# A change to a kernel

A Trainium2 kernel in Tile. Each change is traced through the code before it is run; then its result is given, and at the end why.

## The inputs

From the reference program:

~~~python
D_MODEL = 1024
BATCH = 1
SEQ = 256
DEPTH = 2
GRID_W = 64
CTX_LEN = 256
EPS = 1e-6
N_BRANCH = 3
M_HEADS = 4
M_DH = 128
M_WIDTH = M_HEADS * M_DH
M_CHUNK = 128
M_CONV = 3
M_FGATE_BIAS_LO = 3.0
M_FGATE_BIAS_HI = 6.0
A_HEADS = 8
A_NOPE = 64
A_ROPE = 32
A_VDIM = 64
A_QRANK = 384
A_KVRANK = 256
A_WIDTH = A_HEADS * A_VDIM
ATT_SCALE = (A_NOPE + A_ROPE) ** -0.5
Q_BLOCK = 128
ROPE_THETA = 10000.0
G_GROUPS = 4
G_CHUNK = 128
G_WIDTH = 512
G_DG = G_WIDTH // G_GROUPS
N_GROUPS = 4
EXP_PER_GROUP = 4
N_EXPERTS = N_GROUPS * EXP_PER_GROUP
TOP_K = 2
D_EXPERT = 512
IN_SPLIT = (M_WIDTH, M_WIDTH, M_WIDTH, M_WIDTH, 4 * M_HEADS, A_QRANK, A_KVRANK, A_ROPE,
            G_WIDTH, G_WIDTH, D_MODEL, D_MODEL, D_MODEL)
D_IN = sum(IN_SPLIT)
kernel_name = 'hybrid_mlstm_mla_gmlp_hmoe_diffusion_block'
~~~

The reference program's inputs, by name, type and shape:

~~~text
x: float32 [1, 256, 1024]
c: float32 [1, 1024]
ctx: float32 [1, 256, 1024]
c_ctx: float32 [1024]
w_ada: float32 [2, 1024, 6144]
b_ada: float32 [2, 6144]
norm1: float32 [2, 1024]
norm2: float32 [2, 1024]
final_norm: float32 [1024]
w_in: float32 [2, 1024, 6832]
m_conv: float32 [2, 3, 1024]
m_gate_b: float32 [2, 16]
m_norm: float32 [2, 512]
a_qnorm: float32 [2, 384]
a_wuq: float32 [2, 384, 768]
a_kvnorm: float32 [2, 256]
a_wukv: float32 [2, 256, 1024]
g_ws: float32 [2, 4, 128, 128]
g_bs: float32 [2, 4, 128]
g_vnorm: float32 [2, 512]
w_pa: float32 [2, 512, 1024]
w_pb: float32 [2, 512, 1024]
w_pc: float32 [2, 512, 1024]
w_out: float32 [2, 1024, 1024]
r_group: float32 [2, 1024, 4]
r_group_b: float32 [2, 4]
r_expert: float32 [2, 1024, 16]
r_expert_b: float32 [2, 16]
e_w1: float32 [2, 16, 1024, 512]
e_w3: float32 [2, 16, 1024, 512]
e_w2: float32 [2, 16, 512, 1024]
~~~

## The kernel

This version passes the check below. Parts that the changes do not touch are left out, as marked.

~~~python
from contextlib import ExitStack
import numpy as np
import concourse.bass as bass
import concourse.tile as tile
from concourse import mybir
from concourse.bass import ds
from concourse.masks import make_identity
from concourse._compat import with_exitstack
F32 = mybir.dt.float32
F32R = mybir.dt.float32r
BF16 = mybir.dt.bfloat16
I32 = mybir.dt.int32
AF = mybir.ActivationFunctionType
ALU = mybir.AluOpType
AX = mybir.AxisListType
PSUM = bass.MemoryType.PSUM
DRAM = bass.MemoryType.DRAM
P = 128
D = 1024
KT = 8
TC = 256
T = 512
EPS = 1e-6
NE = 16
DE = 512
NH = 4
AH = 8
ASC = 96 ** -0.5
BIG = float(2 ** 20)
SEGS = ((0, 0, TC), (1, TC, T))
C_BADA, C_N1, C_N2, C_CONV, C_QN, C_KVN, C_MN, C_GVN, C_MGB, C_FN, NVEC = 0, 48, 56, 64, 88, 91, 93, 97, 101, 102, 110
O_MQ, O_MK, O_MV, O_MO, O_MG, O_AQ, O_AKV, O_AKR, O_GU, O_GV, O_BRA, O_BRB, O_BRC = (
    0, 512, 1024, 1536, 2048, 2064, 2448, 2704, 2736, 3248, 3760, 4784, 5808)
PRE0 = 20
HMIX = 3
POOL0 = 0
DVEPT = 1
AHEAD0 = 0
LATE = 2
LATER = 16
TAIL = 4
START1 = 8
WHO0 = "00010011"
WHO1 = "00100000"
POST0 = 20
PRE1 = 18
FIRST0 = ["b2"]*4+["a"]*4
RING0 = ["h"]*8+["w"]*2+["wa"]*2
FIRST1 = []
RING1 = ["h","h","h","h","w","wa","a","a","a"]
YSPLIT = 32
PK = 2
START0 = 18
WHO = "1212101210121222"
TAGS = dict(a=9, w=2, wa=2, wh=2, wl=2, h=8, t2=4, e1=2, e2=2, cz=2, b2=6, ad=1)
SMALL = dict(r8=2, rt=2, gkr=1, mx=4, ars=4, ge=2, dn=2, oh=9, A=2, eq=2, eqm=2, tb=2)
class Ctx:
    def t(self, shape, dt, tag, name=None):
        return self.sb.tile(shape, dt, name=name or tag, tag=tag, bufs=TAGS[tag])
    def s(self, shape, dt, tag, name=None):
        return self.sp.tile(shape, dt, name=name or tag, tag=tag, bufs=SMALL.get(tag, 1))
    def mm(self):
        return self.pm.tile([P, 512], F32, name="mm", tag="mm")
    def bank(self, shape, name):
        return self.ps.tile(shape, F32, name=name, tag="sm")
def preload(g, after, func):
    with g.tc.issue_after(after.ins):
        g.nc.scalar.preload_act_table(func)
def mm3(nc, ps, lh, ll, rh, rl, first, last):
    nc.tensor.matmul(ps, lh, rh, start=first, stop=False)
    nc.tensor.matmul(ps, lh, rl, start=False, stop=False)
    return nc.tensor.matmul(ps, ll, rh, start=False, stop=last)
ROWS = dict(a=4, b2=1, cz=1, t2=1, e2=1)
def unit_rows(tag):
    return ROWS.get(tag, 2)
def split_from(g, hi, lo, src, eng=None):
    g.nc.scalar.activation(hi, src, AF.Copy)
    (eng or g.nc.vector).tensor_tensor(lo, src, hi.bitcast(F32), op=ALU.subtract)
class Pipe:
    def __init__(self, g, tags, look, hl_tags):
        self.g, self.tags, self.look, self.hl_tags = g, tags, look, hl_tags
        self.units, self.items, self.raws, self.ready = [], [], [], []
        self.pos = self.hl_i = self.pool = self.ahead = 0
    def add(self, key, parts, kt, nk, kind=""):
        tag = self.tags(len(self.units))
        nk = min(unit_rows(tag), nk)
        u = len(self.units)
        self.units.append((tag, [p[kt * P:(kt + nk) * P] for p in parts], nk))
        step = 2 if kind != "raw" else nk
        for o in range(0, nk, step):
            self.items.append((key, kt + o, min(step, nk - o), u, o, kind))
        return nk
    def add_matrix(self, key, parts, K, kind=""):
        kt = 0
        while kt < K:
            kt += self.add(key, parts, kt, K - kt, kind)
    def load(self, n):
        g = self.g
        while len(self.raws) < min(n, len(self.units)):
            tag, parts, nk = self.units[len(self.raws)]
            raw = g.t([P, unit_rows(tag), 512], F32, tag, "wraw")
            off = 0
            for src in parts:
                w = src.shape[-1]
                g.nc.sync.dma_start(raw[:, 0:nk, off:off + w], src.rearrange("(k p) f -> p k f", p=P))
                off += w
            self.raws.append((raw, off))
    def fill(self, n):
        g = self.g
        while len(self.ready) < min(n, len(self.items)):
            _, _, nk, u, o, kind = self.items[len(self.ready)]
            self.load(u + 1 + self.ahead)
            raw, w = self.raws[u]
            if kind == "raw":
                self.ready.append(raw)
                continue
            if self.hl_tags[self.hl_i % len(self.hl_tags)] == "a":
                t = g.t([P, 2, 2, 512], F32R, "a", "whl")
                hi, lo = t[:, 0], t[:, 1]
            else:
                hi, lo = g.t([P, 2, 512], F32R, "wh", "whi"), g.t([P, 2, 512], F32R, "wl", "wlo")
            self.hl_i += 1
            if kind == "kv":
                for kk in range(nk):
                    split_from(g, hi[:, kk, :].rearrange("p (s h c) -> p h s c", s=2, c=64),
                               lo[:, kk, :].rearrange("p (s h c) -> p h s c", s=2, c=64),
                               raw[:, o + kk, :].rearrange("p (h s c) -> p h s c", s=2, c=64))
            else:
                eng = g.nc.gpsimd if self.pool and self.hl_i % self.pool == 0 else None
                split_from(g, hi[:, 0:nk, 0:w], lo[:, 0:nk, 0:w], raw[:, o:o + nk, 0:w], eng)
            self.ready.append((hi, lo))
    def peek(self):
        return self.items[self.pos][0]
    def next(self, key):
        self.fill(self.pos + 1 + self.look)
        k, kt, nk = self.items[self.pos][0:3]
        assert k == key, (k, key)
        r = self.ready[self.pos]
        self.ready[self.pos] = None
        self.pos += 1
        return kt, nk, r
    def matrix(self, key, K):
        kt = 0
        while kt < K:
            k0, nk, r = self.next(key)
            assert k0 == kt
            yield kt, nk, r
            kt += nk
            if self.g.ticking:
                tick(self.g)
            early(self.g)
def sweep(nk, n, last):
    return [(kk, c) for c in range(n) for kk in range(nk)] if last else [(kk, c) for kk in range(nk) for c in range(n)]
def fm_group(g, key, K, nch, rhs, ncols, evac):
    ps = [g.mm() for _ in range(nch)]
    for kt, nk, (hi, lo) in g.pipe.matrix(key, K):
        for kk, c in sweep(nk, nch, kt + nk == K):
            k = kt + kk
            rh, rl = rhs(k, c)
            cs = slice(c * P, (c + 1) * P)
            mm3(g.nc, ps[c][:, 0:ncols[c]], hi[:, kk, cs], lo[:, kk, cs], rh, rl, k == 0, k == K - 1)
    for c in range(nch):
        evac(c, ps[c][:, 0:ncols[c]])
def tm_group(g, key, K, tiles, lhs, evac):
    ps = [g.mm() for _ in tiles]
    for kt, nk, (hi, lo) in g.pipe.matrix(key, K):
        for kk, i in sweep(nk, len(tiles), kt + nk == K):
            k = kt + kk
            lh, ll = lhs(k, tiles[i])
            mm3(g.nc, ps[i], lh, ll, hi[:, kk, :], lo[:, kk, :], k == 0, k == K - 1)
    for i, t in enumerate(tiles):
        evac(t, ps[i])
def ada_load(g, l, gi, tag):
    n = 1 if tag == "a" else 2
    res = []
    for kp in range(n):
        raw = g.t([P, KT // n, 256], F32, tag, "adw")
        kr = D // n
        g.nc.sync.dma_start(raw, g.w_ada[l][kp * kr:(kp + 1) * kr, gi * 256:(gi + 1) * 256].rearrange("(k p) f -> p k f", p=P))
        res += [raw[:, kk, :] for kk in range(KT // n)]
    return res
class Ada:
    def __init__(self, g, l, pieces):
        self.g, self.l, self.pieces, self.n = g, l, pieces, 0
    def step(self, raws=None):
# ... lines 186 to 192 left out
        for k in range(KT):
            r = 32 * (k % 4)
            nc.tensor.matmul(self.ps[r:r + 32, :], g.sc62[:, k, 30 - 2 * j:62 - 2 * j], raws[k],
                             start=(j == 0 and k < 4), stop=(j == n - 1 and k >= 4))
        self.n += 1
        if self.n < n:
# ... lines 199 to 205 left out
        while i < n:
            m = i
            while m + 1 < n and self.pieces[m + 1] == self.pieces[m] + 1:
                m += 1
            a, b = 2 * self.pieces[i], 2 * self.pieces[m] + 2
# ... lines 211 to 215 left out
def tick(g, n=1):
    for _ in range(n):
        if g.pending:
            b = g.pending[0]
            b.step()
            if b.n == len(b.pieces):
                g.pending.pop(0)
def early(g):
    if g.first:
        g.first.pop(0)()
def norm_sums(g, xcols, width, dve_busy=False):
# ... lines 227 to 229 left out
    for i in range(n):
        sq = g.t([P, 512], F32, "t2", "sq")
        if i % 2 == 0 or dve_busy:
            nc.scalar.activation(sq[:, 0:width], xcols[i], AF.Square)
# ... lines 234 to 238 left out
def norm_rstd(g, xcols, width, dim, ss=None, between=None):
# ... lines 240 to 242 left out
    ss = ss or norm_sums(g, xcols, width)
    sp = g.t([P, 512], F32, "t2", "sp")
    nc.vector.tensor_copy(sp[0:32 * ng, 0:width], ss[0:32 * ng, 0:width])
    pt = g.bank([P, 4], "sst")
# ... lines 247 to 254 left out
    for i in range(nt):
        nc.tensor.matmul(rr[:, i * P:(i + 1) * P], rs[:, i:i + 1].to_broadcast([P, P]), g.ident, start=True, stop=True)
    return rr, rs
def modulation(g, l, which, A):
    nc = g.nc
    sh, sc, nv = (0, 8, C_N1) if which == 1 else (24, 32, C_N2)
    def scale(k, n):
        nc.vector.scalar_tensor_tensor(A[:, k:k + n, :], g.ada[l][:, sc + k:sc + k + n, :], 1.0,
                                       g.vec[l][:, nv + k:nv + k + n, None].to_broadcast([P, n, 2]), op0=ALU.add, op1=ALU.mult)
    return A, lambda k, s: g.ada[l][:, sh + k, s:s + 1], scale
def norm_mixer(g, l, between=None):
    nc = g.nc
    rr, _ = norm_rstd(g, [g.xT[:, k, :] for k in range(KT)], T, D, g.ss, between)
    g.ss = None
    A, B, scale = modulation(g, l, 1, g.s([P, KT, 2], F32, "A"))
    def chunk(k):
        if k % 2 == 0:
            scale(k, 2)
        u = g.t([P, 512], F32, "t2", "u")
        if l and k % HMIX:
            nc.vector.tensor_tensor(u, g.xT[:, k, :], rr, op=ALU.mult)
            for s, a, b in SEGS:
# ... lines 277 to 285 left out
def h_cols(g, k, a, b):
    return g.h[k][:, 0, a:b], g.h[k][:, 1, a:b]
R_LO, R_HI = slice(64, 96), slice(96, 128)
def rotate(g, dst, src):
    nc = g.nc
    t1 = g.s([P, 256], F32, "rt")
    nc.vector.tensor_tensor(t1[R_LO, :], src[R_LO, :], g.rope[R_LO, 0, :], op=ALU.mult)
    t2 = g.s([P, 256], F32, "rt")
    nc.vector.tensor_tensor(t2[R_LO, :], src[R_HI, :], g.rope[R_HI, 1, :], op=ALU.mult)
    nc.vector.tensor_tensor(dst, t1[R_LO, :], t2[R_LO, :], op=ALU.add)
def attention_proj(g, l):
    nc = g.nc
# ... lines 298 to 302 left out
    def ev1(c, ps):
        if c < 3:
            nc.scalar.activation(aqr[:, c, 0:wq], ps, AF.Copy)
        else:
            nc.vector.tensor_copy(g.gkr, ps)
# ... lines 308 to 312 left out
    def normed(raw, rr, n, width, col):
        if n * width <= 1024:
            hl = g.t([P, 2, n, width], F32R, "a", "nhl")
            hi, lo = hl[:, 0], hl[:, 1]
        else:
            hi, lo = [g.t([P, n, width], F32R, "a", "nhl") for _ in range(2)]
        for c in range(n):
            u = g.t([P, 512], F32, "t2", "u")
            nc.vector.scalar_tensor_tensor(u[:, 0:width], raw[:, c, 0:width], g.vec[l][:, col + c:col + c + 1],
                                           rr[:, 0:width], op0=ALU.mult, op1=ALU.mult)
            split_from(g, hi[:, c, 0:width], lo[:, c, 0:width], u[:, 0:width])
        return hi, lo
    rr, _ = norm_rstd(g, [aqr[:, c, 0:wq] for c in range(3)], wq, 384)
    qh, ql = normed(aqr, rr, 3, wq, C_QN)
    rr, _ = norm_rstd(g, [akr[:, c, :] for c in range(2)], T, 256)
# ... lines 328 to 337 left out
    def uq(gi):
        def evq(c, ps):
            dst = qT(gi * 4 + c)
            lc = TC - q0
            if lc:
                nc.scalar.activation(dst[0:96, 0:lc], ps[0:96, 0:lc], AF.Copy)
            nc.scalar.activation(dst[0:64, lc:wq], ps[0:64, lc:wq], AF.Copy)
            rotate(g, dst[R_LO, lc:wq], ps[:, lc:wq])
        fm_group(g, ("uq", gi), 3, 4,
                 lambda k, c: (qh[:, k, 0:wq], ql[:, k, 0:wq]), [wq] * 4, evq)
# ... lines 348 to 351 left out
        _, _, (hi, lo) = g.pipe.next(("ukv", gi))
# ... lines 353 to 368 left out
    for kt in kt_:
        nc.gpsimd.tensor_copy(kt[R_LO, :, :], g.gkr[R_LO, None, :].to_broadcast([32, 4, 512]))
    if l == 0:
        nc.vector.memset(qt_[1][0:1, 0, 0:1], 0.0)
    yb = g.t([P, 4, 512], F32, "a", "yb")
    for gi in range(2):
# ... lines 375 to 379 left out
def attention(g, l, hp, qT, kT, va, yb):
# ... lines 381 to 383 left out
    for qt in range(q0, 4):
# ... lines 385 to 388 left out
        for h in (2 * hp, 2 * hp + 1):
# ... lines 390 to 402 left out
            for j in range(nk):
                nc.tensor.transpose(pt[:, j, :], pr[:, j * P:(j + 1) * P], g.ident)
            pts.append(g.t([P, 4, P], F32, "e2", "pts"))
            if h % 2 and DVEPT:
                nc.vector.tensor_copy(pts[-1][:, 0:nk, :], pt[:, 0:nk, :])
            else:
# ... lines 409 to 416 left out
def mlstm_gates(g, l):
# ... lines 418 to 422 left out
    for j in range(4):
        nc.tensor.matmul(gT[:, j, 0, :], gr[:, j * P:(j + 1) * P], g.ident[0:16, 0:8], start=True, stop=True)
        t = perm[j]
        nc.tensor.matmul(gT[:, j, 1, :], gr[:, t * P:(t + 1) * P], g.ident[0:16, 8:16], start=True, stop=True)
    gS = g.s([P, 4, 2, 8], F32, "gS")
    nc.vector.tensor_copy(gS, gT)
    e = g.s([P, 4, 2, 4], F32, "ge", "ge1")
    last = nc.scalar.activation(e, gS[:, :, :, 4:8], AF.Abs)
    with g.tc.issue_after(last.ins):
        nc.scalar.preload_act_table_set("natural_log_exp_and_others")
    e2 = g.s([P, 4, 2, 4], F32, "ge", "ge2")
    nc.scalar.activation(e2, e, AF.Exp, scale=-1.0)
    e3 = g.s([P, 4, 2, 4], F32, "ge", "ge3")
    nc.scalar.activation(e3, e2, AF.Ln, bias=1.0)
    lf = g.s([P, 4, 2, 4], F32, "lf")
    nc.vector.scalar_tensor_tensor(lf.rearrange("p a b c -> p (a b) c"),
# ... lines 439 to 452 left out
    for j in range(4):
        nc.tensor.matmul(pa[0:8, j, :], az[:, 0, j, :], g.ident, start=True, stop=False)
        nc.tensor.matmul(pa[0:8, j, :], az[:, 1, j, :], g.anti, start=False, stop=True)
    pe = g.bank([P, 4], "pe")
# ... lines 457 to 460 left out
    be = g.s([8, 4], F32, "be")
# ... lines 462 to 468 left out
    dg = g.s([8, 2, 4, 8], F32, "dg")
    i8 = g.ident[0:8, None, 0:8].to_broadcast([8, 4, 8])
    nc.vector.tensor_tensor(dg[:, 0], i8, mp[:, 0:4, None].to_broadcast([8, 4, 8]), op=ALU.mult)
    nc.vector.tensor_tensor(dg[:, 1], i8, Mr[:, :, P - 1:P].to_broadcast([8, 4, 8]), op=ALU.mult)
# ... lines 473 to 477 left out
    for j in range(4):
        nc.tensor.matmul(pM[:, j].rearrange("p b c -> p (b c)"), Mr[:, j, :], g.ident[0:8, 0:8], start=True, stop=True)
    Mt = g.s([P, 4, 2, 4], F32, "Mt")
    nc.vector.tensor_copy(Mt, pM)
    pM2 = g.bank([P, 4, 4], "pM2")
    nc.tensor.matmul(pM2, g.anti, Mt[:, :, 1, :], start=True, stop=True)
    M = g.s([P, 4, 2, 4], F32, "M")
# ... lines 485 to 487 left out
    for j in range(4):
        nc.tensor.matmul(pR[0:8, j, :], M[:, j].rearrange("p b c -> p (b c)"), g.ident, start=True, stop=True)
    nM = g.s([8, 4, P], F32, "r8", "nM")
    nc.vector.tensor_scalar(nM, pR[0:8], -1.0, None, op0=ALU.mult)
# ... lines 492 to 504 left out
    def evac(c, ps):
        col = C_CONV + which * 4 + c
        wt = lambda tap: g.vec[l][:, col + 8 * tap:col + 8 * tap + 1]
        z = y[:, c, lo_t:T]
        nc.scalar.activation(z, ps, AF.Copy, scale=wt(1))
        for s, x0, x1 in segs:
            x0, x1 = x0 - lo_t, x1 - lo_t
            nc.vector.scalar_tensor_tensor(z[:, x0 + 1:x1], ps[:, x0:x1 - 1], wt(0), z[:, x0 + 1:x1], op0=ALU.mult, op1=ALU.add)
            nc.vector.scalar_tensor_tensor(z[:, x0:x1 - 1], ps[:, x0 + 1:x1], wt(2), z[:, x0:x1 - 1], op0=ALU.mult, op1=ALU.add)
# ... lines 514 to 536 left out
        pt = g.bank([P, 4, P], "pt")
# ... lines 538 to 541 left out
def mlstm(g, l, gates, qc, kc, ktok, v1):
# ... lines 543 to 546 left out
    ST = {}
# ... lines 548 to 550 left out
    for j in range(4):
        for d in range(2):
# ... lines 553 to 570 left out
            if need_out:
# ... lines 572 to 582 left out
                W = g.t([P, NH, P], F32, "e1", "W")
                for h in range(NH):
                    last = nc.scalar.activation(W[:, h, :], pw[:, h, :], AF.Exp, bias=a_[:, j, d, h:h + 1])
                PT = g.t([P, NH, P], F32, "e1", "PT")
# ... lines 587 to 616 left out
def out_tiles(l):
    return range(4) if l == 0 else range(2, 4)
# ... lines 619 to 621 left out
    tiles = out_tiles(l)
# ... lines 623 to 633 left out
def group_squares(g, ms, src, tiles):
    nc = g.nc
    for t in tiles:
        sq = g.t([P, 4, P], F32, "t2", "sqg")
        v = src(t)
        nc.vector.tensor_tensor(sq, v, v, op=ALU.mult)
        nc.vector.tensor_reduce(ms[:, t, :], sq, axis=AX.X, op=ALU.add)
def gmlp(g, l, gv, gu, ms, after):
    nc = g.nc
    tiles = out_tiles(l)
# ... lines 644 to 653 left out
    sl = ms[:, :, tiles[0]:, :]
    with g.tc.issue_after(last.ins):
        last = nc.scalar.activation(sl, sl, AF.Sqrt, scale=1.0 / P, bias=g.eps)
    nc.vector.reciprocal(sl, sl)
    ms = ms[:, 0]
    yc = g.t([P, 4, 512], F32, "a", "yc")
    for t in tiles:
# ... lines 661 to 663 left out
        for c in range(4):
            nc.tensor.matmul(ps[:, c, :], v[:, c, :], gws[:, c, :], start=True, stop=True)
        y = g.t([P, 4, P], F32, "t2", "yg")
        ts_ = slice(t * P, (t + 1) * P)
        for c in range(4):
# ... lines 669 to 671 left out
def mlstm_out(g, l, hs, smo, ms, after):
    nc = g.nc
    tiles = out_tiles(l)
    with g.tc.issue_after(after.ins):
        nc.scalar.activation(smo[:, tiles[0]:, :], smo[:, tiles[0]:, :], AF.Sigmoid)
    ya = g.t([P, 4, 512], F32, "a", "ya")
    for t in tiles:
        y = g.t([P, NH, P], F32, "t2", "ym")
        nc.vector.tensor_tensor(y, hs[:, t], ms[:, t, :, None].to_broadcast([P, NH, P]), op=ALU.mult)
        nc.vector.tensor_tensor(y, y, smo[:, t, :].rearrange("p (h c) -> p h c", c=P), op=ALU.mult)
        pt = g.bank([P, 4, P], "pt")
        for c in range(4):
            nc.tensor.transpose(pt[:, c, :], y[:, c, :], g.ident)
        for c in range(4):
            nc.scalar.activation(ya[:, c, t * P:(t + 1) * P], pt[:, c, :], AF.Copy, scale=g.vec[l][:, C_MN + c:C_MN + c + 1])
    return ya
def hi_lo(g, wd, name):
    if wd == T:
        return [g.t([P, 4, T], F32R, "a", name) for _ in range(2)]
    t = g.t([P, 2, 4, wd], F32R, "a", name)
    return t[:, 0], t[:, 1]
def branch(g, l, off, yx, y, mode, yHL=None):
# ... lines 694 to 699 left out
    for half in range(2):
        sg = [None] * 4
        def ev(c, ps, half=half):
            sg[c] = g.t([P, 512], F32, "b2", "sg")
            last = nc.scalar.activation(sg[c][:, 0:wd], ps, AF.Sigmoid)
            if mode == 2 and half == 1 and c == 3:
                preload(g, last, AF.Sqrt)
        o = off + half * 512
        fm_group(g, ("br", o), KT, 4, lambda k, c: h_cols(g, k, lo_t, T), [wd] * 4, ev)
        def ev2(c, ps, half=half):
            dst = y[half][:, c, 0:wd]
            if mode == 0:
                nc.vector.tensor_tensor(dst, ps, sg[c][:, 0:wd], op=ALU.mult)
            else:
                t = g.t([P, 512], F32, "cz", "bt")
                nc.vector.tensor_tensor(t[:, 0:wd], ps, sg[c][:, 0:wd], op=ALU.mult)
                if mode == 1:
                    nc.vector.tensor_tensor(dst, dst, t[:, 0:wd], op=ALU.add)
                else:
                    nc.vector.tensor_tensor(t[:, 0:wd], dst, t[:, 0:wd], op=ALU.add)
                    split_from(g, yHL[half][0][:, c, 0:wd], yHL[half][1][:, c, 0:wd], t[:, 0:wd])
# ... lines 721 to 740 left out
def mixer(g, l):
# ... lines 742 to 764 left out
        def modulate(i):
            b = Ada(g, 0, (i, 4 + i))
            for gi in b.pieces:
                b.step(raws[gi])
        chunk = norm_mixer(g, l, lambda: modulate(0))
        def pair(i):
            if i:
                modulate(i)
            chunk(2 * i)
            chunk(2 * i + 1)
# ... lines 775 to 806 left out
    if l == 0:
        z = g.t([P, 512], F32, "cz", "zeros")
        nc.gpsimd.memset(z, 0.0)
        for i in range(4):
            nc.gpsimd.dma_start(g.fsum[i * P:(i + 1) * P, :].rearrange("p (q f) -> p q f", q=2), z[:, None, :].to_broadcast([P, 2, 512]))
    lo_t = 0 if l == 0 else TC
    wd = T - lo_t
    segs = [s for s in SEGS if s[1] >= lo_t]
    for half in range(2):
        def ev(c, ps, half=half):
            j = half * 4 + c
            for s, x0, x1 in segs:
                nc.vector.scalar_tensor_tensor(g.xT[:, j, x0:x1], ps[:, x0 - lo_t:x1 - lo_t], g.ada[l][:, 16 + j, s:s + 1],
                                               g.xT[:, j, x0:x1], op0=ALU.mult, op1=ALU.add)
# ... lines 821 to 825 left out
def first_argmax(g, o, v, vmax, shape, tag):
    nc = g.nc
    n = len(shape) - 2
    e = g.s([P, 4] + shape[2:], F32, tag)[:, 0:shape[1]]
    w4 = g.w4[:, None, :] if n == 1 else g.w4[:, None, None, :]
    nc.vector.tensor_tensor(e, v, vmax.to_broadcast(shape), op=ALU.is_equal)
    nc.vector.tensor_tensor(e, e, w4.to_broadcast(shape), op=ALU.mult)
    m = g.s([P, 4] + shape[2:-1] + [1], F32, tag + "m")[:, 0:shape[1]]
    nc.vector.tensor_reduce(m, e, axis=AX.X, op=ALU.max)
    nc.vector.tensor_tensor(o, e, m.to_broadcast(shape), op=ALU.is_equal)
def router_prep(g, l):
    nc = g.nc
    segs = SEGS if l == 0 else SEGS[1:]
    rw = g.t([P, KT, 32], F32, "b2", "rw")
    nc.gpsimd.dma_start(rw, g.rw_d[l])
    A, B, scale = modulation(g, l, 2, g.cp.tile([P, KT, 2], F32, name="A2", tag="A2"))
    scale(0, KT)
    rwa = g.t([P, 2, KT, 32], F32, "b2", "rwa")
    for s, _, _ in segs:
        nc.vector.tensor_tensor(rwa[:, s], rw, A[:, :, s:s + 1].to_broadcast([P, KT, 32]), op=ALU.mult)
# ... lines 846 to 849 left out
    evB = g.cp.tile([P, 2], F32, name="evB", tag="evB")
# ... lines 851 to 854 left out
    cb = g.cp.tile([P, 2, 32], F32, name="cb", tag="cb")
    nc.vector.tensor_tensor(cb, pcB, g.rb[l][:, None, :].to_broadcast([P, 2, 32]), op=ALU.add)
    return A, B, rwa, cb
def route(g, l):
# ... lines 859 to 864 left out
    if l == 0:
        r.xg = [g.t([P, 2, D], F32, "a", "xg") for _ in range(2)]
        for t in r.xg:
            nc.gpsimd.memset(t, 0.0)
    A, B, rwa, cb = g.router
    x0 = segs[0][1]
# ... lines 871 to 873 left out
    for s, a, b in segs:
        for k in range(KT):
            q = 32 * (k % 4)
            nc.tensor.matmul(pl[q:q + 32, a - x0:b - x0], rwa[:, s, k, :], g.xT[:, k, a:b], start=(k < 4), stop=(k >= 4))
    le = g.t([P, 512], F32, "t2", "le")
    nc.scalar.activation(le[:, 0:Tm], pl[:, 0:Tm], AF.Copy)
    plt = g.mm()[:, 0:128].rearrange("p (a b) -> p a b", b=32)
# ... lines 881 to 887 left out
    for k in range(0, KT, 2):
        us = []
        for c in range(2):
            u = g.t([P, 512], F32, "t2", "u")
            us.append(u)
            nc.vector.tensor_tensor(u[:, 0:Tm], g.xT[:, k + c, x0:T], rr[:, 0:Tm], op=ALU.mult)
            for s, a, b in segs:
                o = slice(a - x0, b - x0)
                m = int(WHO[2 * (k + c) + s])
                if m == 1:
                    nc.gpsimd.tensor_scalar(u[:, o], u[:, o], A[:, k + c, s:s + 1], B(k + c, s), op0=ALU.mult, op1=ALU.add)
                elif m == 2:
                    nc.vector.tensor_scalar(u[:, o], u[:, o], A[:, k + c, s:s + 1], B(k + c, s), op0=ALU.mult, op1=ALU.add)
# ... lines 901 to 903 left out
        for j in range(nt // 2):
            pt = g.bank([P, 2, 2, P], "pt")
            for i in range(2):
                for c in range(2):
                    t = 2 * j + i
                    nc.tensor.transpose(pt[:, i, c, :], us[c][:, t * P:(t + 1) * P], g.ident)
            h = r.tok[:, :, f] if l else g.t([P, 2, 256], F32, "b2", "htok")
            nc.scalar.activation(h, pt.rearrange("p i c f -> p i (c f)"), AF.Copy)
            if l == 0:
# ... lines 913 to 926 left out
    first_argmax(g, sel, gl, gm, s4, "gq")
    e2 = sm4("e2r", 4, 4)
    nc.vector.scalar_tensor_tensor(e2, o[0], -3.0e38, el, op0=ALU.mult, op1=ALU.add)
    v2 = sm4("v2m", 4, 1)
    nc.vector.tensor_reduce(v2, e2, axis=AX.X, op=ALU.max)
    first_argmax(g, o[1], e2, v2, s44, "eq")
    r.Ek = Ek = sm("Ek", [P, 2, 4, 4, 4])
    for k in range(2):
        nc.vector.tensor_tensor(Ek[:, k, 0:nt], o[k], sel[:, :, :, None].to_broadcast(s44), op=ALU.mult)
    E = sm("E", [P, 4, 16])
# ... lines 937 to 941 left out
    for i in range(nt + 1):
        for i2 in range(i):
            nc.tensor.matmul(pr[:, i, :], g.onesb, Eb[:, i2, :], start=(i2 == 0), stop=(i == nt and i2 == i - 1))
        if i < nt:
            nc.tensor.matmul(pr[:, i, :], g.slt, Eb[:, i, :], start=(i == 0), stop=True)
    r.rp = rp = sm("rp", [P, 4, 16])
    nc.vector.scalar_tensor_tensor(rp[:, 0:nt], pr[:, 0:nt], 1.0, E[:, 0:nt], op0=ALU.add, op1=ALU.mult)
    def weights():
        r.rk = rk = sm("rk", [P, 5, 16])
        nc.vector.tensor_copy(rk[:, 0:nt + 1], pr[:, 0:nt + 1])
        mc = sm("mc", [P, 1])
        nc.vector.tensor_reduce(mc, rk[:, nt, :], axis=AX.X, op=ALU.max)
        r.mci = g.s([P, 1], I32, "mci")
        nc.vector.tensor_copy(r.mci, mc)
        gd = sm4("gd", 5)
        nc.vector.tensor_tensor(gd[:, :, 0:4], gl, gm.to_broadcast(s4), op=ALU.subtract)
        d = sm4("d21", 4)
        nc.vector.tensor_tensor(d, v2.rearrange("p t a b -> p t (a b)"), v1.rearrange("p t a b -> p t (a b)"), op=ALU.subtract)
        nc.vector.tensor_tensor(d, d, sel, op=ALU.mult)
        nc.vector.tensor_reduce(gd[:, :, 4:5], d, axis=AX.X, op=ALU.add)
        ge = sm4("gexp", 5)
        preload(g, nc.scalar.activation(ge, gd, AF.Exp), AF.Silu)
        gs = sm4("gs", 1)
        nc.vector.tensor_reduce(gs, ge[:, :, 0:4], axis=AX.X, op=ALU.add)
        s2 = sm4("s2", 1)
        nc.vector.tensor_scalar(s2, ge[:, :, 4:5], 1.0, None, op0=ALU.add)
        nc.vector.tensor_tensor(s2, s2, gs, op=ALU.mult)
        r.pw = pw = sm4("pw", 2)
        nc.vector.reciprocal(pw[:, :, 0:1], s2)
        nc.vector.tensor_tensor(pw[:, :, 1:2], pw[:, :, 0:1], ge[:, :, 4:5], op=ALU.mult)
        r.wE = sm4("wE", 16)
        w2 = sm4("wE2", 16)
        for k, dst in ((0, r.wE), (1, w2)):
            nc.vector.tensor_tensor(dst, Ek[:, k, 0:nt].rearrange("p t a b -> p t (a b)"), pw[:, :, k:k + 1].to_broadcast([P, nt, 16]), op=ALU.mult)
        nc.vector.tensor_tensor(r.wE, r.wE, w2, op=ALU.add)
    r.weights = weights
    return r
def overflow_tokens(g, r, i, x):
    nc = g.nc
    for q in range(2):
        if r.tok is None:
            row = g.s([P, 512], F32, "ow")
            nc.sync.dma_start(row, g.h2d[i * P:(i + 1) * P, q * 512:(q + 1) * 512])
        else:
            row = r.tok[:, i, q * 512:(q + 1) * 512]
        pt = g.bank([P, 4, P], "pt")
        for c in range(4):
            nc.tensor.transpose(pt[:, c, :], row[:, c * P:(c + 1) * P], g.ident)
        nc.scalar.activation(x[q], pt, AF.Copy)
def overflow_expert(g, l, x, e, put):
    nc = g.nc
    def product(ps, lhs, wsrc, K, cols):
        for k in range(K):
            raw = g.s([P, 512], F32, "ow")
            nc.sync.dma_start(raw, wsrc[l, ds(e, 1), k * P:(k + 1) * P, cols].rearrange("o p f -> p (o f)"))
            nc.tensor.matmul(ps, lhs(k), raw, start=(k == 0), stop=(k == K - 1))
    ph = []
    for wsrc in (g.e_w1, g.e_w3):
        ph.append(g.mm())
        product(ph[-1], lambda k: x[k // 4][:, k % 4, :], wsrc, KT, slice(0, DE))
    s = g.t([P, 512], F32, "cz", "os")
    nc.scalar.activation(s, ph[0], AF.Silu)
    nc.vector.tensor_tensor(s, s, ph[1], op=ALU.mult)
    pt = g.bank([P, 4, P], "pt")
    for c in range(4):
        nc.tensor.transpose(pt[:, c, :], s[:, c * P:(c + 1) * P], g.ident)
    gt = g.t([P, 4, P], F32, "cz", "ogt")
    nc.scalar.activation(gt, pt, AF.Copy)
    for q in range(2):
        py = g.mm()
        product(py, lambda k: gt[:, k, :], g.e_w2, 4, slice(q * 512, (q + 1) * 512))
        put(q, py)
def overflow(g, l, r, cap, put_tile):
    nc = g.nc
    nt = r.nt
    wt = g.s([P, 4, 16], F32, "ovw")
    nc.vector.tensor_scalar(wt[:, 0:nt], r.rk[:, 0:nt], float(cap) - 0.5, None, op0=ALU.is_gt)
    nc.vector.tensor_tensor(wt[:, 0:nt], wt[:, 0:nt], r.wE, op=ALU.mult)
    x = [g.t([P, 4, P], F32, "e2", "ox") for _ in range(2)]
    acc = [g.t([P, 512], F32, "b2", "acc") for _ in range(2)]
    for i in range(nt):
        overflow_tokens(g, r, i, x)
        for a in acc:
            nc.vector.memset(a, 0.0)
        with g.tc.For_i(0, NE) as e:
            def put(q, py):
                nc.vector.scalar_tensor_tensor(acc[q], py, wt[:, i, ds(e, 1)], acc[q], op0=ALU.mult, op1=ALU.add)
            overflow_expert(g, l, x, e, put)
        put_tile(i, acc)
def w2_view(g, l, e, q):
    return g.e_w2[l, e][:, q * 512:(q + 1) * 512]
def moe_rows(g, r, st, cap=P):
    nc = g.nc
    nt = r.nt
    n_tok = nt * P
    idx = g.s([P, 16, 1], I32, "idx")
    sw = g.s([P, 16], F32, "sw")
    wp = g.s([P, 4, 16, 3], BF16, "wp")
    late = {}
    def slots(e):
        ohs = []
        pt = g.mm()[:, 0:2]
        for i in range(nt):
            oh = g.s([P, P], BF16, "oh")
            ohs.append(oh)
            nc.vector.tensor_scalar(oh, g.iota, r.rp[:, i, e:e + 1], None, op0=ALU.is_equal)
            nc.tensor.matmul(pt, oh, g.pln[:, i, :], start=(i == 0), stop=(i == nt - 1))
        tb = g.s([P, 2], F32, "tb")
        nc.vector.tensor_copy(tb, pt)
        nc.vector.scalar_tensor_tensor(idx[:, e, :], tb[:, 0:1], BIG + 256.0, tb[:, 1:2], op0=ALU.add, op1=ALU.add)
        if e >= NE - LATE:
            tok = g.s([P, 1], F32, "tok")
            nc.vector.scalar_tensor_tensor(tok, tb[:, 0:1], BIG + 256.0, tb[:, 1:2], op0=ALU.add, op1=ALU.add)
            late[e] = [None, g.t([P, 512], F32R, "e2", "C")]
            iota = g.t([P, 512], F32, "t2", "tokens")
            nc.gpsimd.iota(iota, [[1, 512]], base=0, channel_multiplier=0, allow_small_or_imprecise_dtypes=True)
            nc.vector.tensor_scalar(late[e][1], iota, tok, None, op0=ALU.is_equal)
        return ohs
    def slot_weights(e, ohs):
        pt = g.mm()[:, 0:3]
        for i in range(nt):
            nc.tensor.matmul(pt, ohs[i], wp[:, i, e, :], start=(i == 0), stop=(i == nt - 1))
        nc.vector.tensor_reduce(sw[:, e:e + 1], pt, axis=AX.X, op=ALU.add)
    def weight_planes():
        rest = g.s([P, 4, 16], F32, "rest")
        nc.vector.tensor_copy(wp[:, :, :, 0], r.wE)
        nc.vector.tensor_tensor(rest, r.wE, wp[:, :, :, 0], op=ALU.subtract)
        nc.vector.tensor_copy(wp[:, :, :, 1], rest)
        nc.vector.tensor_tensor(wp[:, :, :, 2], rest, wp[:, :, :, 1], op=ALU.subtract)
    xg = r.xg
    def gather(e):
        nc.gpsimd.indirect_dma_start(out=xg[(e // 2) % 2][:, e % 2, :], out_offset=None, in_=g.h2d,
                                     in_offset=bass.IndirectOffsetOnAxis(ap=idx[:, e, 0:1], axis=0),
                                     bounds_check=n_tok - 1, oob_is_err=False)
    def prep(e):
        x = g.t([P, 2, KT, P], F32R, "a", "x")
        for q in range(2):
            pt = g.bank([P, 4, P], "pt")
            for c in range(4):
                k = q * 4 + c
                nc.tensor.transpose(pt[:, c, :], xg[(e // 2) % 2][:, e % 2, k * P:(k + 1) * P], g.ident)
            split_from(g, x[:, 0, q * 4:q * 4 + 4, :], x[:, 1, q * 4:q * 4 + 4, :], pt)
        return x
    def second(e, G):
        pt = g.bank([P, 4, P], "pt")
        for c in range(4):
            nc.tensor.transpose(pt[:, c, :], G[:, c * P:(c + 1) * P], g.ident)
        split = [y_split(e, q) for q in range(2)]
        if not all(split):
            gt = g.t([P, 4, P], F32, "e2", "gt")
            nc.scalar.activation(gt, pt, AF.Copy)
        if any(split):
            gh, gl = [g.t([P, 4, P], F32R, "cz", "gtr") for _ in range(2)]
            split_from(g, gh, gl, pt)
        ysb = g.t([P, 2, D], F32R, "a", "yhl") if e in late else g.t([P, D], F32, "a", "ysb")
        for q in range(2):
            py = g.bank([P, 512], "py")
            for kt, nk, raw in st.matrix(("y", e, q), 4):
                for kk in range(nk):
                    k = kt + kk
                    if split[q]:
                        last = mm3(nc, py, gh[:, k, :], gl[:, k, :], raw[0][:, kk, :], raw[1][:, kk, :], k == 0, k == 3)
                    else:
                        last = nc.tensor.matmul(py, gt[:, k, :], raw[:, kk, :], start=(k == 0), stop=(k == 3))
            f = slice(q * 512, (q + 1) * 512)
            if e not in late:
                nc.scalar.activation(ysb[:, f], py, AF.Copy, scale=sw[:, e:e + 1])
                continue
            nc.scalar.activation(ysb[:, 0, f], py, AF.Copy, scale=sw[:, e:e + 1])
            nc.vector.scalar_tensor_tensor(ysb[:, 1, f], py, sw[:, e:e + 1], ysb[:, 0, f].bitcast(F32), op0=ALU.mult, op1=ALU.subtract)
            late[e][0] = ysb
        if e not in late:
            nc.gpsimd.indirect_dma_start(out=g.fsum, out_offset=bass.IndirectOffsetOnAxis(ap=idx[:, e, 0:1], axis=0),
                                         in_=ysb, in_offset=None, bounds_check=n_tok - 1, oob_is_err=False, compute_op=ALU.add)
        return last
    def load_sums():
        res = [g.t([P, 2, D], F32, "a", "frow") for _ in range(2)]
        for i in range(nt):
            nc.gpsimd.dma_start(res[i // 2][:, i % 2, :], g.fsum[i * P:(i + 1) * P, :])
        return res
    def add_sums(k):
        pt = g.bank([P, nt, P], "pt")
        for i in range(nt):
            nc.tensor.transpose(pt[:, i, :], fs[i // 2][:, i % 2, k * P:(k + 1) * P], g.ident)
        to_x(k, pt.rearrange("p i c -> p (i c)"), WHO0[k] == "1")
    def total(k, e, ps):
        y, C = late[e]
        for part in range(2):
            nc.tensor.matmul(ps, y[:, part, k * P:(k + 1) * P], C, start=(e == NE - LATE and part == 0), stop=(e == NE - 1 and part == 1))
    def to_x(k, ps, by_pool):
        t = g.t([P, 512], F32, "t2", "gated") if by_pool else None
        for s, a, b in SEGS:
            x = g.xT[:, k, a:b]
            if by_pool:
                nc.scalar.activation(t[:, a:b], ps[:, a:b], AF.Copy, scale=g.ada[0][:, 40 + k, s:s + 1])
            else:
                nc.vector.scalar_tensor_tensor(x, ps[:, a:b], g.ada[0][:, 40 + k, s:s + 1], x, op0=ALU.mult, op1=ALU.add)
        if by_pool:
            nc.gpsimd.tensor_tensor(g.xT[:, k, :], g.xT[:, k, :], t, op=ALU.add)
    ohs = {}
    for e in range(2):
        ohs[e] = slots(e)
        gather(e)
    xs = {0: prep(0)}
    r.weights()
    weight_planes()
    for e in range(4):
# ... lines 1149 to 1154 left out
    for e in range(NE):
        if e + 3 < NE:
            gather(e + 3)
        if e + 1 < NE:
            xs[e + 1] = prep(e + 1)
        if e + 4 < NE:
            slot_weights(e + 4, slots(e + 4))
        x = xs.pop(e)
        ph = [g.mm() for _ in range(2)]
        at = [0, 0]
# ... lines 1165 to 1167 left out
            for kk in range(nk):
                k = k0 + kk
                mm3(nc, ph[w], x[:, 0, k, :], x[:, 1, k, :], hi[:, kk, :], lo[:, kk, :], k == 0, k == KT - 1)
            at[w] += nk
        G = g.t([P, 512], F32, "e1", "G")
        last = nc.scalar.activation(G, ph[0], AF.Silu)
        if e == NE - 1:
            preload(g, last, AF.Sqrt)
        nc.vector.tensor_tensor(G, G, ph[1], op=ALU.mult)
        if e == 1:
            cnt = nc.values_load(r.mci[0:1, 0:1], min_val=0, max_val=T)
            with g.tc.If(cnt > cap):
                def put(i, acc):
                    for q in range(2):
                        nc.sync.dma_start(g.fsum[i * P:(i + 1) * P, q * 512:(q + 1) * 512], acc[q])
                overflow(g, 0, r, cap, put)
        if pend is not None:
            last = second(*pend)
            if e == NE - LATE:
                fs = load_sums()
        pend = (e, G)
    ps = {k: g.mm() for k in range(4)}
    for k in range(4):
        total(k, NE - 2, ps[k])
    second(*pend)
    with g.tc.issue_after(last.ins):
        for k in range(KT):
            add_sums(k)
    for k in range(KT):
        if k >= 4:
            ps[k] = g.bank([P, 512], "tot")
            total(k, NE - 2, ps[k])
        total(k, NE - 1, ps[k])
        to_x(k, ps[k], WHO1[k] == "1")
    g.ss = norm_sums(g, [g.xT[:, k, :] for k in range(KT)], T, True)
def moe_chip(g, r, st, cap=64):
    nc = g.nc
    nt = r.nt
    tok = r.tok
    facc = g.t([P, KT, 256], F32, "a", "facc")
    nc.gpsimd.memset(facc, 0.0)
    wE = r.wE
    cnt = nc.values_load(r.mci[0:1, 0:1], min_val=0, max_val=T)
    with g.tc.If(cnt > cap):
        def put(i, acc):
            for q in range(2):
                pt = g.bank([P, 4, P], "pt")
                for c in range(4):
                    nc.tensor.transpose(pt[:, c, :], acc[q][:, c * P:(c + 1) * P], g.ident)
                sl = facc[:, q * 4:q * 4 + 4, i * P:(i + 1) * P]
                nc.vector.tensor_tensor(sl, sl, pt, op=ALU.add)
        overflow(g, 1, r, cap, put)
    def prep(gi):
        oh = g.t([P, 2, 2, P], F32, "e1", "oh2")
        for i in range(nt):
            for s in range(2):
                e = 2 * gi + s
                cs = slice(s * cap, (s + 1) * cap)
                nc.vector.tensor_scalar(oh[:, 0, i, cs], g.iota[:, 0:cap], r.rp[:, i, e:e + 1], None, op0=ALU.is_equal)
                nc.vector.tensor_scalar(oh[:, 1, i, cs], g.iota[:, 0:cap], r.rp[:, i, e:e + 1], wE[:, i, e:e + 1], op0=ALU.is_equal, op1=ALU.mult)
        x = g.t([P, KT, P], F32, "wh", "x1")
        for q in range(2):
            pt = g.bank([P, 4, P], "pt")
            for c in range(4):
                k = q * 4 + c
                for i in range(nt):
                    nc.tensor.matmul(pt[:, c, :], tok[:, i, k * P:(k + 1) * P], oh[:, 0, i, :], start=(i == 0), stop=(i == nt - 1))
            if q == 0:
                nc.scalar.activation(x[:, 0:4, :], pt, AF.Copy)
            else:
                nc.vector.tensor_copy(x[:, 4:8, :], pt)
        return x, oh
    def weights(oh):
        pc = g.bank([P, 2, P], "pcw")
        for i in range(nt):
            nc.tensor.transpose(pc[:, i, :], oh[:, 1, i, :], g.ident)
        cw = g.t([P, 2, P], F32, "e2", "cw")
        nc.vector.tensor_copy(cw, pc)
        return cw
    def second(gi, G, cw):
        pt = g.bank([P, 4, P], "pt")
        for c in range(4):
            nc.tensor.transpose(pt[:, c, :], G[:, c * P:(c + 1) * P], g.ident)
        gt = g.t([P, 4, P], F32, "b2", "gt")
        nc.scalar.activation(gt, pt, AF.Copy)
        ysb = g.t([P, D], F32, "wl", "ysb")
        for q in range(2):
            py = g.bank([P, 512], "py")
            for kt, nk, raws in paired(st, ("y", gi, q), 4):
                for kk in range(nk):
                    k = kt + kk
                    for s in range(2):
                        hs = slice(s * cap, (s + 1) * cap)
                        nc.tensor.matmul(py[hs, :], gt[:, k, hs], raws[s][:, kk, :], start=(k == 0), stop=(k == 3))
            nc.scalar.activation(ysb[:, q * 512:(q + 1) * 512], py, AF.Copy)
        for q in range(4):
            pf = g.bank([P, 2, 256], "pf")
            for c in range(2):
                k = q * 2 + c
                nc.tensor.matmul(pf[:, c, :], ysb[:, k * P:(k + 1) * P], cw.rearrange("p a b -> p (a b)"), start=True, stop=True)
            nc.vector.tensor_tensor(facc[:, q * 2:q * 2 + 2, :], facc[:, q * 2:q * 2 + 2, :], pf, op=ALU.add)
    xs = {0: prep(0)}
    pend = None
    n = NE // 2
    for gi in range(n):
        x, oh = xs.pop(gi)
        ph = [g.mm() for _ in range(2)]
        for w in range(2):
            for kt, nk, raws in paired(st, ("h", gi, w), KT):
                if w and kt == PK:
                    cw = weights(oh)
                    if gi + 1 < n:
                        xs[gi + 1] = prep(gi + 1)
                for kk in range(nk):
                    k = kt + kk
                    for s in range(2):
                        hs = slice(s * cap, (s + 1) * cap)
                        nc.tensor.matmul(ph[w][hs, :], x[:, k, hs], raws[s][:, kk, :], start=(k == 0), stop=(k == KT - 1))
        G = g.t([P, 512], F32, "cz", "G")
        last = nc.scalar.activation(G, ph[0], AF.Silu)
        if gi == n - 1:
            preload(g, last, AF.Sqrt)
        nc.vector.tensor_tensor(G, G, ph[1], op=ALU.mult)
        if pend is not None:
            second(*pend)
        pend = (gi, G, cw)
    second(*pend)
    return facc
def paired(st, key, K):
    kt = 0
    while kt < K:
        a = st.next(key + (0,))
        b = st.next(key + (1,))
        assert a[0:2] == b[0:2] and a[0] == kt
        yield kt, a[1], (a[2], b[2])
        kt += a[1]
def y_split(e, q):
    i = 2 * e + q
    return (i + 1) * YSPLIT // 32 > i * YSPLIT // 32
def stream_rows(g):
    n0 = len(FIRST0)
    st = Pipe(g, lambda i: FIRST0[i] if i < n0 else RING0[(i - n0) % len(RING0)], 3, ["w", "a"])
    st.pool, st.ahead = POOL0, AHEAD0
    def ys(e):
        for q in range(2):
            st.add_matrix(("y", e, q), [w2_view(g, 0, e, q)], 4, "" if y_split(e, q) else "raw")
    for e in range(NE):
        at = [0, 0]
        while min(at) < KT:
            w = 0 if at[0] <= at[1] else 1
            at[w] += st.add(("h", e, w), [(g.e_w1, g.e_w3)[w][0, e]], at[w], KT - at[w])
        if e:
            ys(e - 1)
    ys(NE - 1)
    return st
def stream_pairs(g):
    n0 = len(FIRST1)
    st = Pipe(g, lambda i: FIRST1[i // 2] if i < 2 * n0 else RING1[(i // 2 - n0) % len(RING1)], 0, [])
    def add(key, srcs, K):
        kt = 0
        while kt < K:
            for s in range(2):
                nk = st.add(key + (s,), [srcs[s]], kt, K - kt, "raw")
            kt += nk
    def ys(gi):
        for q in range(2):
            add(("y", gi, q), [w2_view(g, 1, 2 * gi + s, q) for s in range(2)], 4)
    for gi in range(NE // 2):
# ... lines 1336 to 1342 left out
def block_kernel(ctx, tc, x_t, c_t, vecs, w_ada, w_in, w_gk, w_uq2, a_wukv, gws, gbs, w_pa, w_pb, w_pc, w_out,
# ... lines 1344 to 1352 left out
    g.cp = cp = ctx.enter_context(tc.tile_pool(name="cp", bufs=1))
    g.sb = ctx.enter_context(tc.tile_pool(name="sb", bufs=1))
    g.pm = ctx.enter_context(tc.tile_pool(name="pm", bufs=4, space=PSUM))
    g.ps = ctx.enter_context(tc.tile_pool(name="ps", bufs=4, space=PSUM))
    dp = ctx.enter_context(tc.tile_pool(name="dp", bufs=1, space=DRAM))
# ... lines 1358 to 1360 left out
    def const(name, shape, src=None, dt=F32, eng=None):
        t = cp.tile(shape, dt, name=name, tag=name)
        if src is not None:
            (eng or nc.scalar).dma_start(t, src)
        return t
    cs = const("cs", [P, KT, 2], c_t, eng=nc.sync)
    g.sc62 = const("sc62", [P, KT, 62])
    nc.vector.memset(g.sc62, 0.0)
# ... lines 1369 to 1373 left out
    g.lsel = const("lsel", [P, 32], lsel)
    g.ident = const("ident", [P, P])
    make_identity(nc, g.ident)
    g.ones = const("ones", [P, P])
    nc.gpsimd.memset(g.ones, 1.0)
    g.eps = const("eps", [P, 1])
    nc.gpsimd.memset(g.eps, EPS)
    g.triF = const("triF", [P, P])
    nc.gpsimd.affine_select(g.triF, g.ones, [[1, P]], ALU.is_ge, 0.0, base=0, channel_multiplier=-1)
    g.triB = const("triB", [P, P])
    nc.gpsimd.affine_select(g.triB, g.ones, [[-1, P]], ALU.is_ge, 0.0, base=0, channel_multiplier=1)
    g.anti = const("anti", [P, P])
    nc.gpsimd.affine_select(g.anti, g.ones, [[1, P]], ALU.is_equal, 0.0, base=-(P - 1), channel_multiplier=1)
    g.identb = const("identb", [P, P], dt=BF16)
    nc.vector.tensor_copy(g.identb, g.ident)
    g.onesb = const("onesb", [P, P], dt=BF16)
    nc.vector.tensor_copy(g.onesb, g.ones)
    slt = g.t([P, 512], F32, "t2", "sltf")[:, 0:P]
    nc.vector.tensor_tensor(slt, g.triF, g.ident, op=ALU.subtract)
    g.slt = const("slt", [P, P], dt=BF16)
    nc.vector.tensor_copy(g.slt, slt)
    io = g.t([P, 512], F32, "t2", "iotaf")[:, 0:P]
    nc.gpsimd.iota(io, [[1, P]], base=1, channel_multiplier=0, allow_small_or_imprecise_dtypes=True)
    g.iota = const("iota", [P, P], dt=BF16)
    nc.vector.tensor_copy(g.iota, io)
    g.w4 = const("w4", [P, 4])
    nc.gpsimd.iota(g.w4, [[-1, 4]], base=4, channel_multiplier=0, allow_small_or_imprecise_dtypes=True)
    g.rope = const("rope", [P, 2, 256])
    nc.gpsimd.dma_start(g.rope[64:128], rope)
    g.mask = [const(f"mask{d}", [P, P], dt=BF16) for d in range(2)]
    for m, tri in zip(g.mask, (g.triF, g.triB)):
        nc.vector.tensor_scalar(m, tri, -1.0, 1.0e30, op0=ALU.add, op1=ALU.mult)
    io = const("tokens", [P, 4])
    nc.gpsimd.iota(io, [[P, 4]], base=-256, channel_multiplier=1, allow_small_or_imprecise_dtypes=True)
    g.pln = const("pln", [P, 4, 2], dt=BF16)
    nc.vector.memset(g.pln[:, :, 1:2], -BIG)
    nc.vector.tensor_copy(g.pln[:, :, 0:1], io[:, :, None])
    g.rb = [const(f"rb{l}", [P, 32], rb[l:l + 1, :].to_broadcast([P, 32]), eng=nc.gpsimd) for l in range(2)]
    g.ada = [const(f"ada{l}", [P, 48, 2]) for l in range(2)]
    g.h2d = dp.tile([512, D], F32, name="h2d", tag="h2d")
    g.fsum = dp.tile([512, D], F32, name="fsum", tag="fsum")
    g.pending = [Ada(g, l, range(a, b)) for l, a, b in ((0, 8, 16), (0, 16, 24), (1, 0, 8), (1, 8, LATER))]
    with tc.tile_pool(name="mx0", bufs=1) as g.sp:
# ... lines 1417 to 1419 left out
    with tc.tile_pool(name="moe0", bufs=1) as g.sp:
# ... lines 1421 to 1424 left out
    with tc.tile_pool(name="mx1", bufs=1) as g.sp:
# ... lines 1426 to 1428 left out
    with tc.tile_pool(name="moe1", bufs=1) as g.sp:
        r = route(g, 1)
        r.weights()
        facc = moe_chip(g, r, st)
        for k in range(KT):
            x = g.xT[:, k, TC:T]
            nc.vector.scalar_tensor_tensor(x, facc[:, k, :], g.ada[1][:, 40 + k, 1:2], x, op0=ALU.mult, op1=ALU.add)
        rr, _ = norm_rstd(g, [g.xT[:, k, TC:T] for k in range(KT)], TC, D)
        o = g.t([P, KT, 256], F32, "a", "o")
# ... lines 1438 to 1441 left out
def host_layout(inputs):
    f = lambda n: np.asarray(inputs[n])
    A = {}
# ... lines 1445 to 1490 left out
    cc = np.tile(np.arange(64, dtype=np.float32), rows)
# ... lines 1492 to 1504 left out
_OUT = (P, KT, 256)
def from_chip(o):
    return np.ascontiguousarray(np.asarray(o).transpose(2, 1, 0)).reshape(1, 256, D)
def kernel(**inputs):
# ... lines 1509 to 1512 left out
    for name, a in host_layout(inputs).items():
        arrays[f"in_{name}"] = a
        args.append(nc.dram_tensor(f"in_{name}", a.shape, mybir.dt.from_np(a.dtype), kind="ExternalInput").ap())
    args.append(nc.dram_tensor("out_0", _OUT, F32, kind="ExternalOutput").ap())
    with tile.TileContext(nc) as tc:
        block_kernel(tc, *args)
    r = _run(nc, [arrays], core_ids=[0])
    return from_chip(r.results[0]["out_0"])
~~~

## The check

Each version is built for the chip and then run in the instruction-level simulator with its race detector on. The run must end, and the outputs must be finite and agree with the reference within bounds. A version can fail by a data race, a semaphore race, a deadlock, NaN or inf, wrong values, a read of memory that it has not written, or a refusal by the build. The simulator fills memory that was never written with NaN and refuses most reads of bytes that still belong to an earlier tile. Tile gives a tile its slot at its first write; tiles of one tag take their slots in the order in which the code first writes them, while other ready work may be reordered; a deadlock over slots is found when the kernel is built.

## Change 1, to the kernel above

~~~diff
--- before.py
+++ after.py
@@ -33,7 +33,7 @@
     0, 512, 1024, 1536, 2048, 2064, 2448, 2704, 2736, 3248, 3760, 4784, 5808)
 PRE0 = 20
 HMIX = 3
-POOL0 = 0
+POOL0 = (5,7,10,13)
 DVEPT = 1
 AHEAD0 = 0
 LATE = 2
@@ -49,7 +49,6 @@
 FIRST1 = []
 RING1 = ["h","h","h","h","w","wa","a","a","a"]
 YSPLIT = 32
-PK = 2
 START0 = 18
 WHO = "1212101210121222"
 TAGS = dict(a=9, w=2, wa=2, wh=2, wl=2, h=8, t2=4, e1=2, e2=2, cz=2, b2=6, ad=1)
@@ -126,7 +125,7 @@
                                lo[:, kk, :].rearrange("p (s h c) -> p h s c", s=2, c=64),
                                raw[:, o + kk, :].rearrange("p (h s c) -> p h s c", s=2, c=64))
             else:
-                eng = g.nc.gpsimd if self.pool and self.hl_i % self.pool == 0 else None
+                eng = g.nc.gpsimd if self.pool and self.hl_i in self.pool else None
                 split_from(g, hi[:, 0:nk, 0:w], lo[:, 0:nk, 0:w], raw[:, o:o + nk, 0:w], eng)
             self.ready.append((hi, lo))
     def peek(self):
@@ -1017,7 +1016,7 @@
     wt = g.s([P, 4, 16], F32, "ovw")
     nc.vector.tensor_scalar(wt[:, 0:nt], r.rk[:, 0:nt], float(cap) - 0.5, None, op0=ALU.is_gt)
     nc.vector.tensor_tensor(wt[:, 0:nt], wt[:, 0:nt], r.wE, op=ALU.mult)
-    x = [g.t([P, 4, P], F32, "e2", "ox") for _ in range(2)]
+    x = [g.t([P, 4, P], F32, "t2", "ox") for _ in range(2)]
     acc = [g.t([P, 512], F32, "b2", "acc") for _ in range(2)]
     for i in range(nt):
         overflow_tokens(g, r, i, x)
@@ -1207,16 +1206,6 @@
     facc = g.t([P, KT, 256], F32, "a", "facc")
     nc.gpsimd.memset(facc, 0.0)
     wE = r.wE
-    cnt = nc.values_load(r.mci[0:1, 0:1], min_val=0, max_val=T)
-    with g.tc.If(cnt > cap):
-        def put(i, acc):
-            for q in range(2):
-                pt = g.bank([P, 4, P], "pt")
-                for c in range(4):
-                    nc.tensor.transpose(pt[:, c, :], acc[q][:, c * P:(c + 1) * P], g.ident)
-                sl = facc[:, q * 4:q * 4 + 4, i * P:(i + 1) * P]
-                nc.vector.tensor_tensor(sl, sl, pt, op=ALU.add)
-        overflow(g, 1, r, cap, put)
     def prep(gi):
         oh = g.t([P, 2, 2, P], F32, "e1", "oh2")
         for i in range(nt):
@@ -1273,21 +1262,32 @@
         x, oh = xs.pop(gi)
         ph = [g.mm() for _ in range(2)]
         for w in range(2):
+            if w:
+                cw = weights(oh)
+                if gi + 1 < n:
+                    xs[gi + 1] = prep(gi + 1)
             for kt, nk, raws in paired(st, ("h", gi, w), KT):
-                if w and kt == PK:
-                    cw = weights(oh)
-                    if gi + 1 < n:
-                        xs[gi + 1] = prep(gi + 1)
                 for kk in range(nk):
                     k = kt + kk
                     for s in range(2):
                         hs = slice(s * cap, (s + 1) * cap)
                         nc.tensor.matmul(ph[w][hs, :], x[:, k, hs], raws[s][:, kk, :], start=(k == 0), stop=(k == KT - 1))
-        G = g.t([P, 512], F32, "cz", "G")
+        G = g.t([P, 512], F32, "b2", "G")
         last = nc.scalar.activation(G, ph[0], AF.Silu)
         if gi == n - 1:
             preload(g, last, AF.Sqrt)
         nc.vector.tensor_tensor(G, G, ph[1], op=ALU.mult)
+        if gi == 1:
+            cnt = nc.values_load(r.mci[0:1, 0:1], min_val=0, max_val=T)
+            with g.tc.If(cnt > cap):
+                def put(i, acc):
+                    for q in range(2):
+                        pt = g.bank([P, 4, P], "pt")
+                        for c in range(4):
+                            nc.tensor.transpose(pt[:, c, :], acc[q][:, c * P:(c + 1) * P], g.ident)
+                        sl = facc[:, q * 4:q * 4 + 4, i * P:(i + 1) * P]
+                        nc.vector.tensor_tensor(sl, sl, pt, op=ALU.add)
+                overflow(g, 1, r, cap, put)
         if pend is not None:
             second(*pend)
         pend = (gi, G, cw)
~~~

### Trace

1. The diff, hunk by hunk.
- H1: `POOL0` goes from `0` to the tuple `(5,7,10,13)`; it reaches `st.pool` in `stream_rows`.
- H2: `PK` is removed.
- H3: `Pipe.fill` picks GpSimd for the subtract of `split_from` when `self.hl_i in self.pool`; it touches `raw`, `hi`, `lo` (tags wh, wl, a).
- H4: the two `x` tiles of `overflow` move from tag e2 (2 slots) to t2 (4 slots), in both layers; shape [P,4,P] F32.
- H5: the `values_load` and the `If` block leave the head of `moe_chip`.
- H6: `weights(oh)` and `prep(gi+1)` move from w=1, kt=2 to the start of w=1; `G` moves from cz (2) to b2 (6); the `If` block returns at gi == 1, after the write of `G` and before `second(0)`.

2. H2. `PK` appears in the printed code only at `if w and kt == PK`, which H6 deletes. The stream order in `stream_pairs` is partly left out; the order of `paired` calls in `moe_chip` is unchanged: h(0,0), h(0,1), h(1,0), h(1,1), y(0,·).

3. H1 and H3. `hl_i` is incremented before the test, so the 5th, 7th, 10th and 13th split items of the layer-0 expert stream use GpSimd. With `hl_tags = ["w","a"]`, item 5 has index 4 (wh/wl), 7 index 6 (wh/wl), 10 index 9 ("a"), 13 index 12 (wh/wl). Other pipes keep `pool = 0`, and `self.pool and` short-circuits before `in`. Is the instruction legal? `tensor_tensor(lo, src, hi.bitcast(F32), op=ALU.subtract)`: `src` is `raw[:, o:o+nk, 0:w]`, a `g.t` tile in SBUF; `hi` and `lo` are SBUF too. The Trainium skill page "GPSIMD Engine Reference" bars this engine from PSUM only among memories, and lists elementwise tensor_tensor as slow but possible; no operand here is PSUM. The PSUM callers (`prep`, `second`) pass no `eng`. What is new is a float32r output on GpSimd: with `POOL0 = 0` this branch never ran, and the Trainium skill does not say whether GpSimd may write float32r. That stays open as a possible refusal. Ordering: `hi` is written by the activation before the subtract in program order, and Tile draws that dependency. Neighbours on the GpSimd queue are `gather` and the scatter DMAs; the subtract waits on ScalarE and a Sync DMA only, neither of which waits on a later GpSimd instruction in program order.

4. H4 in layer 0. The `If` at e == 1 allocates two t2 tiles. Which t2 tiles are live across the block? In `moe_rows` t2 is used by `tokens` (e ≥ 14, in `slots`), by `gated` after the loop, and in the printed lines of `route` by `le` and `u`, whose readers precede the expert loop. So at e == 1 no t2 tile has a reader after the block; 2 of 4 are taken. A [P,4,128] F32 tile is 2048 bytes per partition, equal to the [P,512] F32 tiles already under t2: no growth. Both `x[q]` are written in `overflow_tokens` by `nc.scalar.activation(x[q], pt, AF.Copy)` before `product` reads them.

5. H6, why the tags matter: slots live across the moved block at gi == 1. A conditional block is scheduled as one unit, so a tile written before and read after it holds its slot throughout, unless that read is reordered ahead of the block.
- e2 (2): `cw` of gi=0 (read in `second(0)`) and `cw` of gi=1 are both live. The block would need e2 for `x` under the old tag; H4 moves it to t2. No other e2 use in `overflow`, `overflow_tokens`, `overflow_expert` or `put`.
- cz (2): the block needs `os` and `ogt`, both at once, since `s` is read by the transposes that feed `gt`. `G0` and `G1` are now under b2, so cz has 2 free.
- b2 (6): live are `G0`, `G1`, and from `router_prep` `rw` and `rwa`, whose printed reader is the `pl` matmul in `route`, before this point. The block adds `acc` ×2: 4 of 6, and still 6 of 6 if `rw` and `rwa` were counted. `htok` is layer 0 only. `B` is a view of `g.ada`, not b2.
- t2: free as in step 4; `r.tok`'s tag is in lines left out.
- pm (4): `ph` of gi=1 are both read before the block (Silu, then `tensor_tensor(G, G, ph[1])`). The block needs two `ph` and `py`: 3 of 4.
- ps (4): `prep(2)` and `weights` banks are all evacuated before the block; inside, `pt` tiles are taken one at a time.
- wh (2): `x1` of gi=2 is live, `oh2` of gi=2 under e1; the block uses neither tag.
- Weight stream: with `look = 0` and `ahead = 0`, `next` itself loads no raw unit ahead of the one it returns; the block loads through tag `ow` in `g.sp`.
Every tag the block asks for has room.

6. H6, slots outside the block. e2: cw0, cw1, then `second(0)` at the end of gi=1 reads cw0, then cw2 at gi=2, w=1. Last trip: cw7 is written after `second(5)`. Two suffice. wh: x(gi+1) is written at the start of w=1 while x(gi) is still read; it takes the slot of x(gi−1), whose matmuls ended in the previous trip. e1: `weights(oh)` reads oh(gi) before `prep(gi+1)`; oh(gi+1) reuses the slot of oh(gi−1). b2 steady state: G(gi−1), G(gi), `gt`: 3 of 6. `cw` is bound at w=1 in every trip, so `pend = (gi, G, cw)` carries the right one.

7. PSUM groups. `prep(gi+1)` now issues between the w=0 and w=1 groups rather than inside w=1. Its banks come from pool ps, `ph` from pm, so no `start=True` clears another group's bits. ph[w] keeps halves at partitions 0–63 and 64–127, separate quadrants, which the Trainium skill page "PSUM — Partial Sum Buffer" treats as independent.

8. `facc` and the block's reads. `nc.gpsimd.memset(facc, 0.0)` precedes everything; `put` adds into it, then `second(0)` adds. At gi == 1 no `second` has been traced yet, so the order of additions is as before. `r.mci`, `r.rk`, `r.wE` are written by `r.weights()` before `moe_chip`; `r.tok` in `route`. `prep(0)` depends on `r.rp`, `wE`, `tok` by its own reads. `overflow_expert` uses Silu, the same function as the surrounding loop, and the Sqrt preload comes at gi=7.

9. Space. `G` is 2048 bytes, matching `sg` under b2. No pool grows; `ovw` and `ow` stay in moe1.

10. Weighing. No certain fault was found. Possible, in the order met: a build refusal of the float32r output on GpSimd (step 3), then a slot deadlock at the moved block through a tile in unprinted lines. The riskiest new access among slots is the block's allocation with cw0, cw1, G0, G1 live; it is closed by `g.t([P, 4, P], F32, "t2", "ox")` and `G = g.t([P, 512], F32, "b2", "G")`. The version is expected to pass.

Verdict before the run: it passes the check (chance of passing: 77 in 100).

### Result

The version passed the check.

## Why change 1 passed

A near version deadlocked:

~~~text
DeadlockException: Deadlock detected!
Tile oh2_13928 (needed by I-13929, InstTensorScalarPtr from kernel.py::1215) is waiting for a slot of tag 'e1' of pool 'sb' (bufs=2); all of that tag's slots are held by oh2_13350, oh2_13776.
Tile ox_13433 (needed by I-13429, BassTileConditionalBlock from kernel.py::1282) is waiting for a slot of tag 'e2' of pool 'sb' (bufs=2); all of that tag's slots are held by cw_13276, cw_13348.
Tile wraw_13850 (needed by I-13851, InstDMACopy from kernel.py::104) is waiting for a slot of tag 'w' of pool 'sb' (bufs=2); all of that tag's slots are held by wraw_13698, wraw_13700.
[cut]
~~~

From that version to this one:

~~~diff
--- before.py
+++ after.py
@@ -1017,5 +1017,5 @@
     nc.vector.tensor_scalar(wt[:, 0:nt], r.rk[:, 0:nt], float(cap) - 0.5, None, op0=ALU.is_gt)
     nc.vector.tensor_tensor(wt[:, 0:nt], wt[:, 0:nt], r.wE, op=ALU.mult)
-    x = [g.t([P, 4, P], F32, "e2", "ox") for _ in range(2)]
+    x = [g.t([P, 4, P], F32, "t2", "ox") for _ in range(2)]
     acc = [g.t([P, 512], F32, "b2", "acc") for _ in range(2)]
     for i in range(nt):
@@ -1273,5 +1273,5 @@
                         hs = slice(s * cap, (s + 1) * cap)
                         nc.tensor.matmul(ph[w][hs, :], x[:, k, hs], raws[s][:, kk, :], start=(k == 0), stop=(k == KT - 1))
-        G = g.t([P, 512], F32, "cz", "G")
+        G = g.t([P, 512], F32, "b2", "G")
         last = nc.scalar.activation(G, ph[0], AF.Silu)
         if gi == n - 1:
~~~

The weakest point is the moved `with g.tc.If(cnt > cap)` at `gi == 1`, placed before `second(*pend)`. The deciding rule comes from the code and the message. A tile written before the block and read after it keeps its slot if that read cannot be reordered ahead of the block, and a tag full of such tiles starves a block that needs a slot of that tag.

Both `cw` tiles (gi=0 and gi=1) are read only in later `second` calls and fill e2's 2 slots. The near version kept `ox` under e2. Its message has `ox_13433`, needed by the conditional block, waiting on `cw_13276, cw_13348`, which are those two tiles: both are numbered below `ox_13433`, and only two `cw` are written before the block at `gi == 1`. The `oh2` and `wraw` waits are likely downstream. Tile found this cycle at build, so no program existed.

`g.t([P, 4, P], F32, "t2", "ox")` moves the request to a 4-slot tag that `moe_chip` does not otherwise use. In the original kernel e2 was safe because the block stood before any `cw`.

`G = g.t([P, 512], F32, "b2", "G")` closes the same trap on cz. There, two `G` tiles read after the block would hold both slots while `os` needs one. The printed message does not name cz, and that edit alone is not run. In b2, the two `G` and two `acc` take 4 of 6 slots.

The trace in hindsight. The forecast was right. Step 5's e2 count decided it.

False steps:
- Step 3, "waits on ScalarE and a Sync DMA only": for items 5, 7 and 13 the subtract first writes a wl tile, so it also waits for TensorE to free that slot.
- Step 5, "both at once, since `s` is read by the transposes": those reads end before `gt` is written from `pt`.
- Step 5, "3 of 4": `overflow_expert` takes four `mm` tiles, two `ph` and two `py`, and both `ph` are read before the first `py` is written, so 3 is neither the total nor the number live at once.
- Step 5, "`rw` and `rwa`, whose printed reader is the `pl` matmul": that holds for `rwa` only; the printed reader of `rw` is the `tensor_tensor` in `router_prep` that writes `rwa`.
- Step 4's list of t2 uses in `moe_rows` omits `sq` of the closing `norm_sums`; it comes after the loop and does not change the count at the block.

The t2 counts in steps 4 and 5 rested on left-out lines (`step`, `route`, `r.tok`'s tag). The pass settles those slots and the build's acceptance of GpSimd's float32r output; that write on a chip is not run.

To carry over. When a `tc.If` block is moved into a pipelined loop, list for each tag it allocates the tiles written before it and read after it, and check that the tag's `bufs` still leaves room for the block's own tiles.
